# A change to a kernel

A Trainium2 kernel in raw Bass. Each change is traced through the code before it is run; then its result is given, and at the end why.

## The inputs

From the reference program:

~~~python
D_MODEL = 1024
BATCH = 1
SEQ = 512
DEPTH = 1
PLE_DIM = 256
ATTN_WIDTH = D_MODEL // 2
DIFF_HEADS = 4
DIFF_HEAD_DIM = ATTN_WIDTH // DIFF_HEADS // 2
CONV_WIDTH = D_MODEL // 2
CONV_KERNEL = 31
N_EXPERTS = 32
TOP_K = 4
EXPERT_FF = D_MODEL
SWIGLU_ALPHA = 1.702
SWIGLU_LIMIT = 7.0
Q_BLOCK = 128
MOE_BLOCK = 128
EPS = 1e-5
IN_COLS = 3 * ATTN_WIDTH + 2 * CONV_WIDTH + 2 * D_MODEL
kernel_name = "hybrid_diffattn_conformer_moe_ple"
_drawn_inputs = setup_inputs
def setup_inputs(seed: int = 0) -> dict:
    key = jax.random.key(seed)
    ks = iter(jax.random.split(key, 32))
    def nrm(shape, fan_in):
        return jax.random.normal(next(ks), shape, jnp.float32) * (fan_in ** -0.5)
    def gain(shape):
        return 1.0 + 0.02 * jax.random.normal(next(ks), shape, jnp.float32)
    def small(shape, s=0.02):
        return s * jax.random.normal(next(ks), shape, jnp.float32)
    L, D, E, F = DEPTH, D_MODEL, N_EXPERTS, EXPERT_FF
    return {
        "x": jax.random.normal(next(ks), (BATCH, SEQ, D), jnp.float32),
        "p": jax.random.normal(next(ks), (DEPTH, BATCH, SEQ, PLE_DIM), jnp.float32),
        "g_mix": gain((L, D)),
        "w_in": nrm((L, D, IN_COLS), D),
        "lambda_q1": small((L, DIFF_HEAD_DIM), 0.1),
        "lambda_k1": small((L, DIFF_HEAD_DIM), 0.1),
        "lambda_q2": small((L, DIFF_HEAD_DIM), 0.1),
        "lambda_k2": small((L, DIFF_HEAD_DIM), 0.1),
        "g_subln": gain((L, 2 * DIFF_HEAD_DIM)),
        "w_attn_out": nrm((L, ATTN_WIDTH, D), ATTN_WIDTH),
        "w_dw": nrm((L, CONV_KERNEL, CONV_WIDTH), CONV_KERNEL),
        "b_dw": small((L, CONV_WIDTH)),
        "g_conv_ln": gain((L, CONV_WIDTH)),
        "b_conv_ln": small((L, CONV_WIDTH)),
        "w_conv_out": nrm((L, CONV_WIDTH, D), CONV_WIDTH),
        "w_o": nrm((L, D, D), D),
        "g_ffn": gain((L, D)),
        "w_router": nrm((L, D, E), D),
        "b_router": small((L, E), 0.01),
        "w_gate_up": nrm((L, E, D, 2 * F), D),
        "b_gate_up": small((L, E, 2 * F)),
        "w_down": nrm((L, E, F, D), F),
        "b_down": small((L, E, D)),
        "w_ple": nrm((L, PLE_DIM, D), PLE_DIM),
        "g_ple": gain((L, D)),
        "w_ple_gate": nrm((L, D, D), D),
        "g_final": gain((D,)),
    }
def setup_inputs(seed=0):
    import zlib
    import numpy as np
    out = dict(_drawn_inputs(seed))
    spreads = {}
    factors = {'b_conv_ln': 3.356,
     'b_gate_up': 6.061,
     'b_down': 6.936,
     'g_ple': 131.88,
     'g_final': 22.187,
     'g_conv_ln': 2.7,
     'g_subln': 2.771}
    for name, (base, spread) in spreads.items():
        noise = np.random.default_rng([zlib.crc32(name.encode()), seed]).standard_normal(out[name].shape)
        drawn = base * np.exp(spread * noise) if base else spread * noise
        out[name] = __import__('jax').numpy.asarray(drawn.astype(out[name].dtype))
    for name, factor in factors.items():
        out[name] = (out[name] * factor).astype(out[name].dtype)
    return out
~~~

## The kernel

This version passes the check below. Parts that the changes do not touch are left out, as marked.

~~~python
from contextlib import ExitStack
# ... lines 2 to 7 stand in the diff
ACT = mybir.ActivationFunctionType
AX_X = mybir.AxisListType.X
P = 128
BANK = 512
EPS = 1e-5
NEG = -1e30
SLOTS = 6
BT = P
def trunk_layer(nc, x, p, g_mix, w_in, lambda_q1, lambda_k1, lambda_q2, lambda_k2, g_subln,
# ... lines 17 to 19 left out
    S, D = x.shape[1], x.shape[2]
    AW = w_attn_out.shape[1]
    CW = w_conv_out.shape[1]
    PLE = p.shape[3]
    E = w_router.shape[2]
    F = w_down.shape[2]
    TAPS = w_dw.shape[1]
    HD = g_subln.shape[1]
    H = AW // HD
    QD = HD // 2
    TOP = 4
    TB = S // P
    KD = D // P
    FT = F // P
    CT = CW // P
    PAD = TAPS - 1
    ZW = S + PAD + 2
    MAXB = S * TOP // BT + E
# ... lines 38 to 43 stand in the diff
    out_t = out.rearrange("a (t q) d -> q (a t) d", q=P)
    u_rows = nc.dram_tensor("u_rows", (S, D), F32, kind="Internal").ap()
    sum_rows = nc.dram_tensor("sum_rows", (S + BT, D), F32, kind="Internal").ap()
# ... lines 47 to 60 left out
    uses = [len([i for i in range(len(dense)) if i % SLOTS == s]) for s in range(SLOTS)]
    with ExitStack() as ctx:
        def sb(name, shape, dt=F32):
            return ctx.enter_context(nc.sbuf_tensor(name, shape, dt))
        def sem(name):
            return ctx.enter_context(nc.semaphore(name))
# ... lines 67 to 77 stand in the diff
        uT = UT[:, :].rearrange("p (k s) -> p k s", k=KD)
# ... lines 79 to 85 stand in the diff
        pple = R1[:, :].rearrange("p (t d) -> p t d", t=TB)
        v_sb = R2[:, 0:2048].rearrange("p (t n) -> p t n", t=TB)
        z = R2[:, 2048:2048 + CT * ZW].rearrange("p (t s) -> p t s", t=CT)
        C0 = 2048 + CT * ZW
        conv = R2[:, C0:C0 + 2048].rearrange("p (t s) -> p t s", t=CT)
        u_tok = R2[:, 0:4096].rearrange("p (t d) -> p t d", t=TB)
        ex = R4[:, 0:2048].rearrange("p (b c k) -> p b c k", b=2, c=2)
        a_T = R4[:, 2048:3072].rearrange("p (b s) -> p b s", b=2)
        sg = R4[:, 3072:5120].rearrange("p (t s) -> p t s", t=4)
        junk = R4[:, 0:D]
# ... lines 96 to 106 stand in the diff
            q0 += n
            return R2[:, q0 - n:q0]
        lg = rt(TB * E).rearrange("p (t e) -> p t e", t=TB)
# ... lines 110 to 115 left out
        oh_j = UT[:, 0:16 * BT].rearrange("p (t k j) -> p t k j", t=TB, k=TOP)
        oh_r = R2[:, 0:16 * 3 * MAXB].rearrange("p (t k a b) -> p t k a b", t=TB, k=TOP, a=3)
        ident = sb("ident", [P, P])
        ones = sb("ones", [P, P])
        before = sb("before", [P, P])
        cmask = sb("cmask", [P, P])
        iota = sb("iota", [P, BT])
        tokid = sb("tokid", [P, TB])
# ... lines 124 to 131 stand in the diff
        rs = sb("rs", [P, TB])
        rr = sb("rr", [P, TB])
        oss = sb("oss", [P, TB, H])
# ... lines 135 to 166 left out
        from_tab = sb("from_tab", [BT, MAXB], I32)
        to_tab = sb("to_tab", [BT, MAXB], I32)
        from_c = sb("from_c", [BT, 1], I32)
        to_c = sb("to_c", [BT, 1], I32)
        gate_c = sb("gate_c", [BT, 1])
# ... lines 172 to 176 left out
        ring_in = [sem(f"ring_in{s}") for s in range(SLOTS)]
# ... lines 178 to 188 left out
        setup_out = sem("setup_out")
# ... lines 190 to 239 left out
        ple_out = sem("ple_out")
        u_stored = sem("u_stored")
        sum_stored = sem("sum_stored")
# ... lines 243 to 250 stand in the diff
        sig_ready = sem("sig_ready")
# ... lines 252 to 258 stand in the diff
        h2_in = sem("h2_in")
        pg = sem("pg")
        pg_sig = sem("pg_sig")
# ... lines 262 to 268 stand in the diff
                      "ple": (ple_mm, 8)}
        block = ctx.enter_context(nc.Block())
        def slot_of(name):
# ... lines 272 to 278 left out
        GUC, DNC = 4, 2
# ... lines 280 to 286 left out
        def chunk_slot(c):
            return flat(ring[:, c, :], 8 if c < GUC else 4)
        @block.sync
        def _(sp):
            sp.dma_start(x_sb, x_t).then_inc(x_in, 16)
            for i, (name, src) in enumerate(dense):
                if i >= SLOTS:
                    sp.wait_ge(*multiplied[dense[i - SLOTS][0]])
                k = src.shape[1]
                n = k * src.shape[2]
                sp.dma_start(flat(slot_of(name)[:, 0:n], k), src).then_inc(ring_in[i % SLOTS], 16)
                if name == "wo1":
                    sp.wait_ge(branch, KD)
                    sp.dma_start(x_sb, x_t).then_inc(x_again, 16)
                if name == "ple":
                    sp.dma_start(p_sb, p_t).then_inc(p_in, 16)
            for c in range(SLOTS):
                lies = max(i for i in range(len(dense)) if i % SLOTS == c)
                sp.wait_ge(*multiplied[dense[lies][0]])
                sp.dma_start(chunk_slot(c), expert_chunk(0, c)).then_inc(ring_in[c], 16)
            sp.wait_ge(tables, 1)
            with sp.Fori(1, E) as e:
# ... lines 309 to 321 stand in the diff
            for t in range(TB):
                sp.wait_ge(out_ready, t + 1)
                sp.dma_start(out_t[:, t, :], u_tok[:, t, :]).then_inc(out_stored, 16)
            sp.wait_ge(out_stored, 16 * TB)
        @block.gpsimd
        def _(pool):
            n = 0
            def link(ins):
                nonlocal n
                n += 1
                ins.then_inc(pool_step, 1)
                pool.wait_ge(pool_step, n)
# ... lines 334 to 355 left out
            nc.gpsimd.dma_start(sum_rows[S:S + BT, :], y_sb).then_inc(sum_stored, 16)
            pool.wait_ge(sum_stored, 16)
            pool.wait_ge(base_ready, 2 * TB)
            nc.gpsimd.dma_start(sum_rows[0:S, :].rearrange("(t q) d -> q t d", q=P), x_sb)\
                .then_inc(sum_stored, 16)
            pool.wait_ge(u_stored, 16)
            pool.wait_ge(tables, 1)
            total = pool.value_load(starti[0:1, E:E + 1], min_val=1, max_val=MAXB - 1)
            link(nc.gpsimd.tensor_copy(from_c[:, :], from_tab[:, 0:1]))
# ... lines 365 to 385 stand in the diff
                                             in_=y_sb, in_offset=None, compute_op=ALU.add)\
                    .then_inc(scattered, 16)
                pool.wait_ge(scattered, (b + 1) * 16)
                nc.gpsimd.sem_inc(y_free, 1)
            pool.wait_ge(gathered, (total + 1) * 16)
        @block.scalar
        def _(act):
            n = 0
            def link(ins):
                nonlocal n
                n += 1
                ins.then_inc(act_step, 1)
                act.wait_ge(act_step, n)
            def row(v):
                return v.rearrange("(a n) -> a n", a=1) if len(v.shape) == 1 else v
            def load(dst, src):
                act.dma_start(dst, src).then_inc(small_in, 16)
            act.dma_start(gB[0][:, :], g_mix.to_broadcast([P, D])).then_inc(gains_in[0], 16)
            act.dma_start(gB[1][:, :], g_ffn.to_broadcast([P, D])).then_inc(gains_in[1], 16)
            load(R1[0:TAPS, 0:512], w_dw.rearrange("l j c -> (l j) c"))
# ... lines 406 to 412 stand in the diff
            load(b_rt[:, :], b_router.to_broadcast([P, E]))
            load(w_rt[:, :, :], w_router.rearrange("l (k q) e -> q (l k) e", q=P))
            act.wait_ge(consts, 9)
# ... lines 416 to 418 left out
            nc.scalar.activation(rs[:, :], ss[:, :], ACT.Sqrt, bias=epsc[:, 0:1], scale=1.0 / D)\
                .then_inc(roots, 1)
            for t in range(TB):
                for h in range(2):
                    act.wait_ge(turned, 2 * t + h + 1)
                    nc.scalar.activation(uT[:, 4 * h:4 * h + 4, t * P:(t + 1) * P],
                                         ps[:, 4 + (2 * t + h) % 4, :].rearrange("p (k s) -> p k s", k=4),
                                         ACT.Copy).then_inc(turned_out, 1)
            act.wait_ge(zpad0, 1)
            for i in range(20):
# ... lines 429 to 431 left out
                if j == 0:
                    ins = nc.scalar.activation(z[:, t, PAD:PAD + S], src, ACT.Copy)
                elif j == 1:
# ... lines 435 to 441 stand in the diff
                    ins = nc.scalar.activation(kT[:, t, :], src, ACT.Copy)
                else:
                    ins = nc.scalar.activation(v_sb[:, t, :], src, ACT.Copy)
                ins.then_inc(proj_out, 1)
            nc.scalar.activation(lame[:, :], lam2[:, :], ACT.Exp).then_inc(lam_exp, 1)
            def exps(i):
# ... lines 448 to 451 left out
                for c in range(2):
                    nc.scalar.activation(ex[:, i % 2, c, 0:w], ps[:, 4 + 2 * (i % 2) + c, 0:w], ACT.Exp,
                                         bias=nmx[:, i % 2, c:c + 1],
                                         accum_out=den[:, i % 2, c:c + 1]).then_inc(exped, 1)
            def turned_a(i):
# ... lines 457 to 460 left out
                nc.scalar.activation(a_T[:, i % 2, 0:w], ps[:, i % 2, 0:w], ACT.Copy).then_inc(a_out, 1)
            def results(i):
                h, t = i // TB, i % TB
                act.wait_ge(pv, i + 1)
                nc.scalar.activation(o_tok[:, t, h * HD:(h + 1) * HD], ps[:, 2, (i % 4) * P:(i % 4 + 1) * P],
                                     ACT.Copy).then_inc(o_cp, 1)
# ... lines 467 to 478 left out
            act.wait_ge(conv_c, CT)
# ... lines 480 to 485 left out
            nc.scalar.activation(ors[:, :, :], oss[:, :, :], ACT.Sqrt, bias=epsc[:, 1:2],
                                 scale=1.0 / (HD * (1.0 - LAM_INIT) ** 2)).then_inc(o_root, 1)
            for t in range(CT):
                act.wait_ge(conv_n, t + 1)
                nc.scalar.activation(sg[:, t, :], conv[:, t, :], ACT.Sigmoid,
                                     bias=cvec[:, t, TAPS + 2:TAPS + 3],
                                     scale=cvec[:, t, TAPS + 1:TAPS + 2]).then_inc(conv_ready, 1)
            for h in range(H):
                act.wait_ge(o_turned, h + 1)
                nc.scalar.activation(o_T[:, h, :], ps[:, h, :], ACT.Copy).then_inc(o_out, 1)
# ... lines 496 to 503 left out
            act.wait_ge(m_ready, KD)
            for t in range(TB):
                act.wait_ge(h1_half, 2 * t + 2)
                link(nc.scalar.activation(junk, x_sb[:, t, :], ACT.Square, accum_out=ss[:, t:t + 1]))
                nc.scalar.activation(rs[:, t:t + 1], ss[:, t:t + 1], ACT.Sqrt, bias=epsc[:, 0:1],
                                     scale=1.0 / D).then_inc(roots, 1)
                for h in range(2):
                    act.wait_ge(turned, 8 + 2 * t + h + 1)
                    nc.scalar.activation(uT[:, 4 * h:4 * h + 4, t * P:(t + 1) * P],
                                         ps[:, 4 + (2 * t + h) % 4, :].rearrange("p (k s) -> p k s", k=4),
                                         ACT.Copy).then_inc(turned_out, 1)
            act.dma_start(gB[0][:, :], g_ple.to_broadcast([P, D])).then_inc(gains_in[0], 16)
# ... lines 516 to 521 stand in the diff
                act.wait_ge(ptr, k + 1)
                nc.scalar.activation(pT[:, k, :], ps[:, 2 + k, :], ACT.Copy).then_inc(pT_out, 1)
            for i in range(2 * TB):
                act.wait_ge(ple_mm, i + 1)
                nc.scalar.activation(pple[:, i // 2, (i % 2) * 512:(i % 2 + 1) * 512], ps[:, 4 + i % 2, :],
                                     ACT.Copy).then_inc(ple_out, 1)
# ... lines 528 to 550 stand in the diff
                link(nc.scalar.activation(junk, x_sb[:, t, :], ACT.Square, accum_out=ss[:, t:t + 1]))
            nc.scalar.activation(rs[:, :], ss[:, :], ACT.Sqrt, bias=epsc[:, 0:1], scale=1.0 / D)\
                .then_inc(roots, 1)
            for t in range(TB):
                for h in range(2):
                    act.wait_ge(turned, 16 + 2 * t + h + 1)
                    nc.scalar.activation(uT[:, 4 * h:4 * h + 4, t * P:(t + 1) * P],
                                         ps[:, 4 + (2 * t + h) % 4, :].rearrange("p (k s) -> p k s", k=4),
                                         ACT.Copy).then_inc(turned_out, 1)
            for i in range(2 * TB):
# ... lines 561 to 563 left out
                nc.scalar.activation(sg[:, i % 4, :], ps[:, i % 4, :], ACT.Sigmoid).then_inc(pg_sig, 1)
            for t in range(TB):
                act.wait_ge(h3_half, 2 * t + 2)
                link(nc.scalar.activation(junk, x_sb[:, t, :], ACT.Square, accum_out=ss[:, t:t + 1]))
                nc.scalar.activation(rs[:, t:t + 1], ss[:, t:t + 1], ACT.Sqrt, bias=epsc[:, 0:1],
                                     scale=1.0 / D).then_inc(roots, 1)
        @block.vector
        def _(dve):
            n = 0
            def link(ins):
                nonlocal n
                n += 1
                ins.then_inc(dve_step, 1)
                dve.wait_ge(dve_step, n)
            def norm(src, dst, g):
                for t in range(TB):
                    nc.vector.scalar_tensor_tensor(dst[:, t, :], src[:, t, :], rr[:, t:t + 1], g[:, :],
                                                   ALU.mult, ALU.mult).then_inc(normed, 1)
            dve.wait_ge(roots, 1)
            dve.wait_ge(gains_in[0], 16)
            link(nc.vector.reciprocal(rr[:, :], rs[:, :]))
            norm(x_sb, x_sb, gB[0])
# ... lines 586 to 593 stand in the diff
            for t in range(CT):
# ... lines 595 to 601 stand in the diff
                                        cvec[:, t, TAPS:TAPS + 1], ALU.mult, ALU.add).then_inc(conv_tap, 1)
            with dve.Fori(1, TAPS) as j:
                for t in range(CT):
                    dve.wait_ge(conv_tap, j * CT + (t + 1 - CT))
                    nc.vector.scalar_tensor_tensor(conv[:, t, :], z[:, t, bass.ds(j, S)],
                                                   cvec[:, t, bass.ds(j, 1)], conv[:, t, :],
                                                   ALU.mult, ALU.add).then_inc(conv_tap, 1)
            dve.wait_ge(conv_tap, TAPS * CT)
# ... lines 610 to 623 left out
            def mix(i):
# ... lines 625 to 630 left out
                nc.vector.scalar_tensor_tensor(ex[:, b, 0, 0:w], ex[:, b, 1, 0:w], nrl[:, b:b + 1],
                                               ex[:, b, 0, 0:w], ALU.mult, ALU.add).then_inc(mixed, 1)
# ... lines 633 to 646 left out
            for t in range(CT):
                nc.vector.tensor_tensor(conv[:, t, :], conv[:, t, :], ex[:, 0, 1, :], ALU.mult).then_inc(conv_n, 1)
# ... lines 649 to 655 left out
            for t in range(CT):
# ... lines 657 to 659 left out
                nc.vector.tensor_tensor(conv[:, t, :], conv[:, t, :], sg[:, t, :], ALU.mult).then_inc(conv_out, 1)
            for k in range(KD):
# ... lines 662 to 666 left out
                nc.vector.tensor_tensor(mT[:, k, :], mT[:, k, :], sg[:, k % 2, :], ALU.add).then_inc(m_ready, 1)
            dve.wait_ge(x_again, 16)
            dve.wait_ge(gains_in[1], 16)
            for t in range(TB):
                for h in range(2):
# ... lines 672 to 674 left out
                    nc.vector.tensor_tensor(xs, xs, ps[:, i % 4, :], ALU.add).then_inc(h1_half, 1)
                dve.wait_ge(roots, 1 + t + 1)
                link(nc.vector.reciprocal(rr[:, t:t + 1], rs[:, t:t + 1]))
                nc.vector.scalar_tensor_tensor(u_tok[:, t, :], x_sb[:, t, :], rr[:, t:t + 1], gB[1][:, :],
                                               ALU.mult, ALU.mult).then_inc(normed, 1)
# ... lines 680 to 732 left out
            link(nc.vector.tensor_tensor(oh_j.rearrange("p t k j -> p (t k) j"),
                                         iota[:, :].unsqueeze(1).to_broadcast([P, nj, BT]),
                                         slf[:, 0, :].unsqueeze(2).to_broadcast([P, nj, BT]), ALU.is_equal))
            link(nc.vector.tensor_tensor(oh_r[:, :, :, 2, :].rearrange("p t k b -> p (t k) b"),
                                         iota[:, 0:MAXB].unsqueeze(1).to_broadcast([P, nj, MAXB]),
                                         slf[:, 1, :].unsqueeze(2).to_broadcast([P, nj, MAXB]), ALU.is_equal))
            link(nc.vector.tensor_tensor(oh_r[:, :, :, 1, :].rearrange("p t k b -> p (t k) b"),
                                         oh_r[:, :, :, 2, :].rearrange("p t k b -> p (t k) b"),
                                         gate[:, :, :].rearrange("p t k -> p (t k)").unsqueeze(2)
                                         .to_broadcast([P, nj, MAXB]), ALU.mult))
# ... lines 743 to 748 stand in the diff
            link(nc.vector.tensor_copy(gate_tab[:, :], tab[:, 1, :]))
            link(nc.vector.tensor_scalar(inval, tab[:, 2, :], -1.0, 1.0, ALU.mult, ALU.add))
            link(nc.vector.scalar_tensor_tensor(tabf[:, 1, :], inval, spare[:, 0:1], tabf[:, 0, :],
                                                ALU.mult, ALU.add))
            link(nc.vector.tensor_copy(from_tab[:, :], tabf[:, 0, :]))
            nc.vector.tensor_copy(to_tab[:, :], tabf[:, 1, :]).then_inc(tables, 1)
            for i in range(2 * TB):
                dve.wait_ge(bdn, i + 1)
# ... lines 757 to 791 stand in the diff
            norm(x_sb, u_tok, gB[0])
            dve.wait_ge(gains_in[1], 32)
            for i in range(2 * TB):
# ... lines 795 to 797 left out
                link(nc.vector.tensor_tensor(sg[:, i % 4, :], sg[:, i % 4, :], pple[:, t, sl], ALU.mult))
                nc.vector.tensor_tensor(x_sb[:, t, sl], x_sb[:, t, sl], sg[:, i % 4, :], ALU.add)\
                    .then_inc(h3_half, 1)
            for t in range(TB):
# ... lines 802 to 804 left out
                nc.vector.scalar_tensor_tensor(u_tok[:, t, :], x_sb[:, t, :], rr[:, t:t + 1], gB[1][:, :],
                                               ALU.mult, ALU.mult).then_inc(out_ready, 1)
        @block.tensor
        def _(pe):
            def mm(o, a, b, start, stop, **kw):
                return nc.tensor.matmul(o, a, b, start=start, stop=stop, **kw)
            def arrived(name):
                i = at[name]
                pe.wait_ge(ring_in[i % SLOTS], 16 * (i // SLOTS + 1))
            def turn_rows(src, i):
                t, h = i // 2, i % 2
                for k in range(4):
                    last = nc.tensor.transpose(ps[:, 4 + i % 4, k * P:(k + 1) * P],
                                               src[:, t, (4 * h + k) * P:(4 * h + k + 1) * P], ident[:, :])
                last.then_inc(turned, 1)
            def weights(name, k):
                n = 8 if k == KD else k
                return flat(slot_of(name)[:, 0:n * (4096 // n)], n)
# ... lines 823 to 834 stand in the diff
                    pe.wait_ge(normed, i // 2 + 1)
                if i >= 4:
# ... lines 837 to 843 stand in the diff
                    arrived(name)
                if i >= 4:
                    pe.wait_ge(proj_out, i - 3)
                w = weights(name, KD)
                for k in range(KD):
                    cs = slice((i % 4) * P, (i % 4 + 1) * P)
                    if name == "v":
                        last = mm(ps[:, i % 4, :], uT[:, k, cs], w[:, k, :], k == 0, k == KD - 1)
# ... lines 852 to 883 left out
            for i in range(NI + 2):
                if i < NI:
                    score(i)
                if i == 2:
                    pe.wait_ge(conv_tap, TAPS * CT)
# ... lines 889 to 895 left out
            pe.wait_ge(conv_sq, CT)
# ... lines 897 to 919 left out
            for k in range(KD):
# ... lines 921 to 925 left out
                if k == 0:
                    pe.wait_ge(o_out, H)
                    pe.wait_ge(conv_out, CT)
# ... lines 929 to 951 left out
            pe.wait_ge(m_ready, KD)
# ... lines 953 to 1001 left out
            for i in range(2 * TB):
# ... lines 1003 to 1005 left out
                mm(ps[:, 2 + h, :], gdT[:, t * P:(t + 1) * P], b_dn[:, h * 512:(h + 1) * 512], True, True)\
# ... lines 1007 to 1010 left out
            def turn_x():
                for k in range(KD):
# ... lines 1013 to 1055 stand in the diff
                if i >= 4:
                    pe.wait_ge(turned_out, 16 + i - 3)
                turn_rows(u_tok, i)
            pe.wait_ge(turned_out, 24)
            for i in range(2 * TB):
                t, h = i // 2, i % 2
                if i < 2:
                    pe.wait_ge(ring_in[h], 16 * (uses[h] + E + 1))
# ... lines 1064 to 1087 left out
~~~

## The check

Each version is built for the chip and then run in the instruction-level simulator with its race detector on. The run must end, and the outputs must be finite and agree with the reference within bounds. A version can fail by a data race, a semaphore race, a deadlock, NaN or inf, wrong values, a read of memory that it has not written, or a refusal by the build. The simulator fills memory that was never written with NaN and refuses most reads of bytes that still belong to an earlier tile. The race detector takes semaphore waits and drains, with what follows from them, as order. Queue order serves between TensorE's matmuls and transposes, except in the row-tile case below; on another engine it does not order a compute instruction's write after an earlier compute instruction's read, whatever the distance. It also counts as data races, when nothing orders them, two engines on one PSUM bank and 32-partition quadrant, reads included; two matmuls from different row tiles of one tiling mode into one bank and quadrant; and two Pool instructions in which different Q7 cores both read or both write the same 16 partitions, the cores being counted from each operand's start partition. A wait on an engine's compute instruction covers its earlier compute instructions. Most reads of SBUF or PSUM bytes last written under another tensor's name are refused, padding included.

## Change 1, to the kernel above

~~~diff
--- before.py
+++ after.py
@@ -2,6 +2,7 @@
 import concourse.bass as bass
 from concourse import mybir
 F32 = mybir.dt.float32
+F32R = mybir.dt.float32r
 I32 = mybir.dt.int32
 U32 = mybir.dt.uint32
 ALU = mybir.AluOpType
@@ -38,6 +39,7 @@
     SCALE = float(QD) ** -0.5
     LAM_INIT = 0.2
     ALPHA, LIMIT = 1.702, 7.0
+    NB, KP = 4, 2
     assert (S, D, AW, CW, E, F, H) == (512, 1024, 512, 512, 32, 1024, 4) and TB == 4
     x_t = x.rearrange("a (t q) d -> q (a t) d", q=P)
     p_t = p.rearrange("l a (t q) d -> q (l a t) d", q=P)
@@ -67,11 +69,15 @@
         ps = ctx.enter_context(nc.psum_tensor("ps", [P, 8, BANK], F32))
         ring = sb("ring", [P, SLOTS, 4096])
         X = sb("X", [P, TB * D])
-        UT = sb("UT", [P, KD * S])
         R1 = sb("R1", [P, 4096])
-        R2 = sb("R2", [P, 2048 + CT * ZW + 2048])
-        R4 = sb("R4", [P, 5120])
         gB = [sb("gB0", [P, D]), sb("gB1", [P, D])]
+        RW = 2048 + CT * ZW + 2048
+        with ExitStack() as first_use:
+            UT, R2, R4 = (first_use.enter_context(nc.sbuf_tensor(name, [P, w], F32)) for name, w in
+                          (("UT", KD * S),
+                           ("R2", RW),
+                           ("R4", 5120)))
+        UTr, R2r, R4r = sb("UTr", [P, KD * S], F32R), sb("R2r", [P, RW], F32R), sb("R4r", [P, 5120], F32R)
         x_sb = X[:, :].rearrange("p (t d) -> p t d", t=TB)
         o_tok = X[:, 0:2048].rearrange("p (t d) -> p t d", t=TB)
         o_T = X[:, 2048:4096].rearrange("p (h s) -> p h s", h=H)
@@ -79,7 +85,6 @@
         qT = R1[:, 0:2048].rearrange("p (h s) -> p h s", h=H)
         kT = R1[:, 2048:4096].rearrange("p (h s) -> p h s", h=H)
         vecs = R1[0:TAPS + 3, 0:512]
-        bgu = R1[:, 512:1024].rearrange("p (a n) -> p a n", a=2)
         lamb = R1[:, 1024:1280].rearrange("p (a n) -> p a n", a=4)
         lprod = R1[:, 1280:1408].rearrange("p (a n) -> p a n", a=2)
         mT = R1[:, :].rearrange("p (k s) -> p k s", k=KD)
@@ -96,11 +101,15 @@
         xg = R4[0:BT, 0:1024]
         b_dn = R4[0:E, 0:1024]
         y_sb = R4[0:BT, 1024:2048]
-        xT = R4[:, 2048:3072].rearrange("p (k n) -> p k n", k=KD)
-        hT = R4[:, 3072:4096].rearrange("p (k n) -> p k n", k=FT)
-        gl_b = R4[:, 4096:5120].rearrange("p (b t g n) -> p b t g n", b=2, t=2, g=2)
-        gate_b, lin_b, sig_b, lg_b = (R2[:, 4096 + 512 * i:4608 + 512 * i].rearrange("p (b t n) -> p b t n", b=2, t=2)
-                                      for i in range(4))
+        x_hi = R4r[:, 2048:3072]
+        x_lo = R4r[:, 3072:4096]
+        hT = R4[:, 4096:5120].rearrange("p (k n) -> p k n", k=FT)
+        bgu = R4[0:2 * E, 3072:5120]
+        bgu_parts = R2r[0:2 * E, 4096:6144]
+        w_hi = R2r[:, 0:4096].rearrange("p (b k n) -> p b k n", b=NB, k=KP)
+        w_lo = UTr[:, 0:4096].rearrange("p (b k n) -> p b k n", b=NB, k=KP)
+        gate_b, lin_b, sig_b, lg_b, h_tok = (X[:, 512 * i:512 * (i + 1)].rearrange("p (b n) -> p b n", b=2)
+                                             for i in range(5))
         q0 = C0
         def rt(n):
             nonlocal q0
@@ -124,8 +133,12 @@
         spare = sb("spare", [BT, 1])
         gsub = sb("gsub", [P, HD])
         cvec = sb("cvec", [P, CT, TAPS + 3])
-        bias = sb("bias", [P, E, FT, 2])
-        bias_e = sb("bias_e", [P, FT, 2])
+        eye2 = sb("eye2", [2 * E, E])
+        own = sb("own", [2 * E, 2, E])
+        bounds = sb("bounds", [2 * E, 2])
+        sel2 = sb("sel2", [2 * E, 2, MAXB])
+        sel_tab = sb("sel_tab", [2 * E, MAXB])
+        sel_c = sb("sel_c", [2 * E, P], F32R)
         b_rt = sb("b_rt", [P, E])
         w_rt = sb("w_rt", [P, KD, E])
         ss = sb("ss", [P, TB])
@@ -243,8 +256,21 @@
         gathered = sem("gathered")
         scattered = sem("scattered")
         cols_ready = sem("cols_ready")
+        from_ready = sem("from_ready")
+        to_ready = sem("to_ready")
         x_turned = sem("x_turned")
-        xT_ready = sem("xT_ready")
+        x_hi_ready = sem("x_hi_ready")
+        hi_ready = sem("hi_ready")
+        lo_ready = sem("lo_ready")
+        piece_used = sem("piece_used")
+        bgu_in = sem("bgu_in")
+        bgu_hi = sem("bgu_hi")
+        bgu_split = sem("bgu_split")
+        sel_ready = sem("sel_ready")
+        x_split = sem("x_split")
+        down_in = sem("down_in")
+        h_turned = sem("h_turned")
+        hT_ready = sem("hT_ready")
         gu_done = sem("gu_done")
         gu_read = sem("gu_read")
         gate_ready = sem("gate_ready")
@@ -252,7 +278,6 @@
         h_ready = sem("h_ready")
         dve_block = sem("dve_block")
         down_done = sem("down_done")
-        y_read = sem("y_read")
         y_ready = sem("y_ready")
         y_free = sem("y_free")
         passed = {"pe": sem("pe_passed"), "pool": sem("pool_passed")}
@@ -262,7 +287,8 @@
         h3_half = sem("h3_half")
         out_ready = sem("out_ready")
         out_stored = sem("out_stored")
-        SMALL = 12 * 16
+        SMALL = 11 * 16
+        PC = KD // KP
         multiplied = {"conv_a": (proj, 4), "conv_g": (proj, 8), "q": (proj, 12), "k": (proj, 16), "v": (proj, 20),
                       "ga0": (gates, 4), "gb0": (gates, 4), "ga1": (gates, 8), "gb1": (gates, 8),
                       "ao": (branch, 8), "co": (branch, 8), "wo0": (wo_done, 7), "wo1": (wo_done, 8),
@@ -309,13 +335,13 @@
                 first = sp.value_load(starti[0:1, bass.ds(e, 1)], min_val=1, max_val=MAXB - 1)
                 for c in range(SLOTS):
                     if c < GUC:
-                        sp.wait_ge(gu_done, first * GUC + (c + 1))
+                        sp.wait_ge(lo_ready, first * (GUC * PC) + (c + 1) * PC)
                     else:
                         sp.wait_ge(down_done, first * DNC + (c + 1 - GUC))
                     sp.dma_start(chunk_slot(c), expert_chunk(e, c)).then_inc(ring_in[c], 16)
             total = sp.value_load(starti[0:1, E:E + 1], min_val=1, max_val=MAXB - 1)
             for c in range(2):
-                sp.wait_ge(gu_done, total * GUC + (c + 1))
+                sp.wait_ge(lo_ready, total * (GUC * PC) + (c + 1) * PC)
                 sp.dma_start(flat(ring[:, c, :], KD), cols(w_pg_v, c)).then_inc(ring_in[c], 16)
             sp.wait_ge(y_free, total + 1)
             sp.dma_start(x_sb, sum_rows[0:S, :].rearrange("(t q) d -> q t d", q=P)).then_inc(h2_in, 16)
@@ -365,21 +391,27 @@
             nc.gpsimd.indirect_dma_start(out=xg, out_offset=None, in_=u_rows[:, :],
                                          in_offset=bass.IndirectOffsetOnAxis(ap=from_c[:, 0:1], axis=0))\
                 .then_inc(gathered, 16)
+            nc.gpsimd.memset(gate_c[:, :], 0.0).then_inc(cols_ready, 1)
+            nc.gpsimd.tensor_copy(sel_c[:, :], sel_tab[:, 0:1].to_broadcast([2 * E, P])).then_inc(sel_ready, 1)
             pool.wait_ge(sum_stored, 32)
             nc.gpsimd.sem_inc(y_free, 1)
             with pool.Fori(0, total) as b:
                 pool.wait_ge(gathered, (b + 1) * 16)
                 pool.wait_ge(x_turned, b + 1)
-                nc.gpsimd.tensor_copy(from_c[:, :], from_tab[:, bass.ds(b + 1, 1)]).then_inc(cols_ready, 1)
-                pool.wait_ge(cols_ready, b * 3 + 1)
+                nc.gpsimd.tensor_copy(from_c[:, :], from_tab[:, bass.ds(b + 1, 1)]).then_inc(from_ready, 1)
+                pool.wait_ge(from_ready, b + 1)
                 nc.gpsimd.sem_inc(passed["pool"], 1)
                 nc.gpsimd.indirect_dma_start(out=xg, out_offset=None, in_=u_rows[:, :],
                                              in_offset=bass.IndirectOffsetOnAxis(ap=from_c[:, 0:1], axis=0))\
                     .then_inc(gathered, 16)
-                nc.gpsimd.tensor_copy(to_c[:, :], to_tab[:, bass.ds(b, 1)]).then_inc(cols_ready, 1)
+                pool.wait_ge(y_ready, b * 2 + 2)
                 nc.gpsimd.tensor_copy(gate_c[:, :], gate_tab[:, bass.ds(b, 1)]).then_inc(cols_ready, 1)
-                pool.wait_ge(cols_ready, b * 3 + 3)
-                pool.wait_ge(y_ready, (b + 1) * 2)
+                nc.gpsimd.tensor_copy(to_c[:, :], to_tab[:, bass.ds(b, 1)]).then_inc(to_ready, 1)
+                pool.wait_ge(gu_done, b * GUC + GUC)
+                nc.gpsimd.tensor_copy(sel_c[:, :], sel_tab[:, bass.ds(b + 1, 1)].to_broadcast([2 * E, P]))\
+                    .then_inc(sel_ready, 1)
+                pool.wait_ge(to_ready, b + 1)
+                pool.wait_ge(y_ready, b * 2 + 4)
                 nc.gpsimd.sem_inc(passed["pool"], 1)
                 nc.gpsimd.indirect_dma_start(out=sum_rows[:, :],
                                              out_offset=bass.IndirectOffsetOnAxis(ap=to_c[:, 0:1], axis=0),
@@ -406,7 +438,6 @@
             load(R1[TAPS:TAPS + 1, 0:512], b_dw)
             load(R1[TAPS + 1:TAPS + 2, 0:512], g_conv_ln)
             load(R1[TAPS + 2:TAPS + 3, 0:512], b_conv_ln)
-            load(bgu, b_gate_up.rearrange("l e (i n) -> (l e i) n", i=FT).rearrange("(a r) n -> r a n", a=2))
             for j, v in enumerate((lambda_q1, lambda_k1, lambda_q2, lambda_k2)):
                 load(lamb[:, j, :], v.to_broadcast([P, QD]))
             load(gsub[:, :], g_subln.to_broadcast([P, HD]))
@@ -435,7 +466,7 @@
                     ins = nc.scalar.activation(sg[:, t, :], src, ACT.Sigmoid)
                 elif j == 2:
                     if t == 0:
-                        act.wait_ge(setup_out, 2)
+                        act.wait_ge(setup_out, 1)
                         act.wait_ge(lam_dot, 1)
                     ins = nc.scalar.activation(qT[:, t, :], src, ACT.Copy, scale=SCALE)
                 elif j == 3:
@@ -516,6 +547,9 @@
             act.wait_ge(normed, 2 * TB)
             act.dma_start(gB[1][:, :], row(g_final).to_broadcast([P, D])).then_inc(gains_in[1], 16)
             act.dma_start(b_dn, b_down.rearrange("l e d -> (l e) d")).then_inc(bdn_in, 16)
+            for a in range(2):
+                act.dma_start(bgu[a * E:(a + 1) * E, :], b_gate_up.rearrange("l e n -> (l e) n"))\
+                    .then_inc(bgu_in, 16)
             act.wait_ge(top_ready, 1)
             nc.scalar.activation(ge[:, :, :], gd[:, :, :], ACT.Exp).then_inc(gexp, 1)
             for k in range(PLE // P):
@@ -528,23 +562,55 @@
             act.wait_ge(gd_turned, 1)
             nc.scalar.activation(gdT, ps[0:E, 6, :], ACT.Copy).then_inc(gdT_out, 1)
             act.wait_ge(tables, 1)
-            total = act.value_load(starti[0:1, E:E + 1], min_val=1, max_val=MAXB - 1)
-            with act.Fori(0, total) as b:
-                act.wait_ge(x_turned, b + 1)
-                nc.scalar.activation(xT, ps[:, 4:6, :].rearrange("p a (k n) -> p (a k) n", n=BT), ACT.Copy)\
-                    .then_inc(xT_ready, 1)
-                for c in range(GUC):
-                    act.wait_ge(gate_ready, b * GUC + c + 1)
-                    nc.scalar.activation(sig_b[:, c % 2], gate_b[:, c % 2], ACT.Sigmoid, scale=ALPHA)\
-                        .then_inc(sig_ready, 1)
-                act.wait_ge(cols_ready, b * 3 + 3)
+            act.wait_ge(bgu_in, 32)
+            nc.scalar.activation(bgu_parts, bgu, ACT.Copy).then_inc(bgu_hi, 1)
+            def results_out(b, more=0):
+                act.wait_ge(cols_ready, b + 1)
                 act.wait_ge(y_free, b + 1)
-                act.wait_ge(down_done, b * DNC + 2 * DNC)
+                act.wait_ge(down_done, b * DNC + DNC)
                 for h in range(2):
                     nc.scalar.activation(y_sb[:, h * 512:(h + 1) * 512], ps[0:BT, 6 + h, :], ACT.Copy,
                                          scale=gate_c[:, 0:1]).then_inc(y_ready, 1)
-                act.wait_ge(y_ready, b * 2 + 2)
-                nc.scalar.sem_inc(y_read, 2)
+            with act.Fori(0, E) as e:
+                first = act.value_load(starti[0:1, bass.ds(e, 1)], min_val=0, max_val=MAXB - 1)
+                end = act.value_load(starti[0:1, bass.ds(e + 1, 1)], min_val=1, max_val=MAXB - 1)
+                with act.Fori(first, end) as b:
+                    def hi(p):
+                        c = p // PC
+                        if p % PC == 0:
+                            act.wait_ge(ring_in[c], (e + (uses[c] + 1)) * 16)
+                        act.wait_ge(piece_used, b * (GUC * PC) + (p + 1))
+                        nc.scalar.activation(w_hi[:, p % NB], chunk_slot(c)[:, p % PC * KP:(p % PC + 1) * KP, :],
+                                             ACT.Copy).then_inc(hi_ready, 1)
+                    def hT_out(c):
+                        act.wait_ge(h_turned, b * GUC + (c + 3))
+                        nc.scalar.activation(hT[:, 2 * c:2 * c + 2, :],
+                                             ps[:, 2 + c % 2, 0:2 * BT].rearrange("p (k n) -> p k n", k=2),
+                                             ACT.Copy).then_inc(hT_ready, 1)
+                    act.wait_ge(x_turned, b + 1)
+                    nc.scalar.activation(x_hi, ps[:, 4:6, :].rearrange("p a n -> p (a n)"), ACT.Copy)\
+                        .then_inc(x_hi_ready, 1)
+                    for p in range(PC):
+                        hi(p)
+                    results_out(b)
+                    for c in range(GUC):
+                        if c < GUC - 1:
+                            for p in range(PC * (c + 1), PC * (c + 2)):
+                                hi(p)
+                                if c >= 1 and p % PC == 1:
+                                    hT_out(c - 1)
+                        else:
+                            hT_out(c - 1)
+                            act.wait_ge(ring_in[GUC], (e + (uses[GUC] + 1)) * 16)
+                            nc.scalar.sem_inc(down_in, 1)
+                        act.wait_ge(gate_ready, b * GUC + c + 1)
+                        nc.scalar.activation(sig_b[:, c % 2], gate_b[:, c % 2], ACT.Sigmoid, scale=ALPHA)\
+                            .then_inc(sig_ready, 1)
+                    hT_out(GUC - 1)
+                    act.wait_ge(ring_in[GUC + 1], (e + (uses[GUC + 1] + 1)) * 16)
+                    nc.scalar.sem_inc(down_in, 1)
+            total = act.value_load(starti[0:1, E:E + 1], min_val=1, max_val=MAXB - 1)
+            results_out(total)
             act.wait_ge(h2_in, 16)
             act.wait_ge(x_turned, total + 1)
             for t in range(TB):
@@ -586,8 +652,7 @@
             dve.wait_ge(setup_tr, 1)
             nc.vector.tensor_copy(cvec[:, :, :], ps[:, 0, 0:CT * (TAPS + 3)].rearrange("p (t j) -> p t j", t=CT))\
                 .then_inc(setup_out, 1)
-            nc.vector.tensor_copy(bias[:, :, :, :].rearrange("p (a e) i g -> p a g (e i)", a=2),
-                                  ps[:, 1, :].rearrange("p (a g r) -> p a g r", a=2, g=2)).then_inc(setup_out, 1)
+            link(nc.vector.tensor_tensor(eye2[:, :], ident[0:2 * E, 0:E], ident[0:2 * E, E:2 * E], ALU.add))
             dve.wait_ge(small_in, SMALL)
             link(nc.vector.tensor_tensor(lprod, lamb[:, 0:4:2, :], lamb[:, 1:4:2, :], ALU.mult))
             nc.vector.tensor_reduce(lam2[:, :], lprod, AX_X, ALU.add).then_inc(lam_dot, 1)
@@ -595,7 +660,7 @@
                 dve.wait_ge(proj_out, CT + t + 1)
                 nc.vector.tensor_tensor(z[:, t, PAD:PAD + S], z[:, t, PAD:PAD + S], sg[:, t, :], ALU.mult)\
                     .then_inc(z_ready, 1)
-            dve.wait_ge(setup_out, 2)
+            dve.wait_ge(setup_out, 1)
             for t in range(CT):
                 dve.wait_ge(z_ready, t + 1)
                 nc.vector.tensor_scalar(conv[:, t, :], z[:, t, 0:S], cvec[:, t, 0:1],
@@ -743,6 +808,13 @@
             for t in range(TB):
                 nc.vector.tensor_scalar(oh_r[:, t, :, 0, :], oh_r[:, t, :, 2, :], tokid[:, t:t + 1], None, ALU.mult)\
                     .then_inc(onehots, 1)
+            link(nc.vector.tensor_tensor(own[:, 0, :], startf[0:2 * E, 0:E], eye2[:, :], ALU.mult))
+            link(nc.vector.tensor_tensor(own[:, 1, :], startf[0:2 * E, 1:E + 1], eye2[:, :], ALU.mult))
+            link(nc.vector.tensor_reduce(bounds[:, :], own[:, :, :], AX_X, ALU.add))
+            for a in range(2):
+                link(nc.vector.tensor_scalar(sel2[:, a, :], iota[0:2 * E, 0:MAXB], bounds[:, a:a + 1], None,
+                                             ALU.is_ge))
+            link(nc.vector.tensor_tensor(sel_tab[:, :], sel2[:, 0, :], sel2[:, 1, :], ALU.subtract))
             dve.wait_ge(table, 1)
             tab = ps[0:BT, 7, 0:3 * MAXB].rearrange("p (a b) -> p a b", a=3)
             link(nc.vector.tensor_copy(tabf[:, 0, :], tab[:, 0, :]))
@@ -757,35 +829,46 @@
                 xs = x_sb[:, i // 2, (i % 2) * 512:(i % 2 + 1) * 512]
                 nc.vector.tensor_tensor(xs, xs, ps[:, 2 + i % 2, :], ALU.add).then_inc(base_ready, 1)
             dve.wait_ge(tables, 1)
-            nc.vector.sem_inc(gu_read, GUC)
-            with dve.Fori(0, E) as e:
-                first = dve.value_load(starti[0:1, bass.ds(e, 1)], min_val=0, max_val=MAXB - 1)
-                last = dve.value_load(starti[0:1, bass.ds(e + 1, 1)], min_val=1, max_val=MAXB - 1)
-                nc.vector.tensor_copy(bias_e[:, :, :], bias[:, bass.ds(e, 1), :, :]
-                                      .rearrange("p a i g -> p (a i) g")).then_inc(setup_out, 1)
-                with dve.Fori(first, last) as b:
-                    for c in range(GUC):
-                        o = c % 2
-                        dve.wait_ge(gu_done, b * GUC + (c + 1 + GUC))
-                        if c == 0:
-                            dve.wait_ge(setup_out, e + 3)
-                        g4 = ps[:, c, 0:4 * BT].rearrange("p (t g n) -> p t g n", t=2, g=2)
-                        nc.vector.tensor_tensor(gl_b[:, o], g4,
-                                                bias_e[:, 2 * c:2 * c + 2, :].unsqueeze(3)
-                                                .to_broadcast([P, 2, 2, BT]), ALU.add).then_inc(gu_read, 1)
-                        dve.wait_ge(gu_read, b * GUC + (c + 1 + GUC))
-                        nc.vector.tensor_scalar(gate_b[:, o], gl_b[:, o, :, 0, :], LIMIT, None, ALU.min)\
-                            .then_inc(gate_ready, 1)
-                        nc.vector.tensor_scalar(lin_b[:, o], gl_b[:, o, :, 1, :], LIMIT, -LIMIT, ALU.min, ALU.max)\
-                            .then_inc(dve_block, 1)
-                        dve.wait_ge(gate_ready, b * GUC + c + 1)
-                        dve.wait_ge(dve_block, b * (2 * GUC) + 2 * c + 1)
-                        nc.vector.scalar_tensor_tensor(lg_b[:, o], lin_b[:, o], 1.0, gate_b[:, o],
-                                                       ALU.add, ALU.mult).then_inc(dve_block, 1)
-                        dve.wait_ge(dve_block, b * (2 * GUC) + 2 * c + 2)
-                        dve.wait_ge(sig_ready, b * GUC + c + 1)
-                        nc.vector.tensor_tensor(hT[:, 2 * c:2 * c + 2, :], lg_b[:, o], sig_b[:, o], ALU.mult)\
-                            .then_inc(h_ready, 1)
+            nc.vector.sem_inc(gu_read, 2)
+            nc.vector.sem_inc(lo_ready, GUC * PC)
+            dve.wait_ge(bgu_hi, 1)
+            nc.vector.tensor_tensor(bgu_parts[E:2 * E, :], bgu[E:2 * E, :], bgu_parts[E:2 * E, :].bitcast(F32),
+                                    ALU.subtract).then_inc(bgu_split, 1)
+            total = dve.value_load(starti[0:1, E:E + 1], min_val=1, max_val=MAXB - 1)
+            with dve.Fori(0, total) as b:
+                def lo(p):
+                    c = p // PC
+                    dve.wait_ge(hi_ready, b * (GUC * PC) + (p + 1))
+                    nc.vector.tensor_tensor(w_lo[:, p % NB], chunk_slot(c)[:, p % PC * KP:(p % PC + 1) * KP, :],
+                                            w_hi[:, p % NB].bitcast(F32), ALU.subtract).then_inc(lo_ready, 1)
+                lo(0)
+                dve.wait_ge(x_hi_ready, b + 1)
+                dve.wait_ge(bgu_split, 1)
+                nc.vector.tensor_tensor(x_lo, ps[:, 4:6, :].rearrange("p a n -> p (a n)"), x_hi.bitcast(F32),
+                                        ALU.subtract).then_inc(x_split, 1)
+                for p in range(1, PC):
+                    lo(p)
+                dve.wait_ge(sum_stored, 32)
+                for c in range(GUC):
+                    o = c % 2
+                    if c < GUC - 1:
+                        for p in range(PC * (c + 1), PC * (c + 2)):
+                            lo(p)
+                    dve.wait_ge(gu_done, b * GUC + (c + 1))
+                    g2 = ps[0:BT, c % 2, :].rearrange("p (n g) -> p g n", g=2)
+                    nc.vector.tensor_scalar(gate_b[:, o], g2[:, 0, :], LIMIT, None, ALU.min)\
+                        .then_inc(gate_ready, 1)
+                    nc.vector.tensor_scalar(lin_b[:, o], g2[:, 1, :], LIMIT, -LIMIT, ALU.min, ALU.max)\
+                        .then_inc(gu_read, 1)
+                    dve.wait_ge(gate_ready, b * GUC + c + 1)
+                    dve.wait_ge(gu_read, b * GUC + (c + 3))
+                    nc.vector.scalar_tensor_tensor(lg_b[:, o], lin_b[:, o], 1.0, gate_b[:, o],
+                                                   ALU.add, ALU.mult).then_inc(dve_block, 1)
+                    dve.wait_ge(dve_block, b * GUC + (c + 1))
+                    dve.wait_ge(sig_ready, b * GUC + (c + 1))
+                    dve.wait_ge(h_turned, b * GUC + (c + 1))
+                    nc.vector.tensor_tensor(h_tok[:, o], lg_b[:, o], sig_b[:, o], ALU.mult)\
+                        .then_inc(h_ready, 1)
             dve.wait_ge(roots, 1 + TB + 1)
             dve.wait_ge(gains_in[0], 32)
             link(nc.vector.reciprocal(rr[:, :], rs[:, :]))
@@ -823,12 +906,8 @@
             pe.wait_ge(consts, 9)
             pe.wait_ge(small_in, SMALL)
             for t in range(CT):
-                nc.tensor.transpose(ps[:, 0, t * (TAPS + 3):(t + 1) * (TAPS + 3)],
-                                    vecs[:, t * P:(t + 1) * P], ident[0:TAPS + 3, 0:TAPS + 3])
-            for a in range(2):
-                for g in range(2):
-                    last = nc.tensor.transpose(ps[:, 1, (2 * a + g) * P:(2 * a + g + 1) * P],
-                                               bgu[:, a, g:2 * P:2], ident[:, :])
+                last = nc.tensor.transpose(ps[:, 0, t * (TAPS + 3):(t + 1) * (TAPS + 3)],
+                                           vecs[:, t * P:(t + 1) * P], ident[0:TAPS + 3, 0:TAPS + 3])
             last.then_inc(setup_tr, 1)
             for i in range(2 * TB):
                 if i % 2 == 0:
@@ -837,7 +916,7 @@
                     pe.wait_ge(turned_out, i - 3)
                 turn_rows(x_sb, i)
             pe.wait_ge(turned_out, 8)
-            pe.wait_ge(setup_out, 2)
+            pe.wait_ge(setup_out, 1)
             for i in range(20):
                 name = ("conv_a", "conv_g", "q", "k", "v")[i // 4]
                 if i % 4 == 0:
@@ -1013,43 +1092,65 @@
                     last = nc.tensor.transpose(ps[:, 4 + k // 4, (k % 4) * BT:(k % 4 + 1) * BT],
                                                xg[:, k * P:(k + 1) * P], ident[:, :])
                 last.then_inc(x_turned, 1)
-            nc.tensor.sem_inc(y_read, 2)
-            nc.tensor.sem_inc(gu_done, GUC)
+            nc.tensor.sem_inc(piece_used, NB)
+            nc.tensor.sem_inc(h_turned, 2)
+            nc.tensor.sem_inc(hT_ready, 2)
             nc.tensor.sem_inc(down_done, DNC)
             pe.wait_ge(gathered, 16)
             turn_x()
-            with pe.Fori(0, E) as e:
-                first = pe.value_load(starti[0:1, bass.ds(e, 1)], min_val=0, max_val=MAXB - 1)
-                end = pe.value_load(starti[0:1, bass.ds(e + 1, 1)], min_val=1, max_val=MAXB - 1)
-                with pe.Fori(first, end) as b:
-                    pe.wait_ge(xT_ready, b + 1)
-                    for c in range(GUC):
-                        pe.wait_ge(ring_in[c], (e + (uses[c] + 1)) * 16)
-                        pe.wait_ge(gu_read, b * GUC + (c + 1))
-                        w = chunk_slot(c)
-                        for tg in range(4):
-                            t, g = tg // 2, tg % 2
-                            for j in range(KD):
-                                last = mm(ps[:, c, tg * BT:(tg + 1) * BT],
-                                          w[:, j, t * 2 * P + g:(t + 1) * 2 * P:2], xT[:, j, :],
-                                          j == 0, j == KD - 1)
-                        last.then_inc(gu_done, 1)
-                    for c in range(2):
-                        pe.wait_ge(ring_in[GUC + c], (e + (uses[GUC + c] + 1)) * 16)
-                        w = chunk_slot(GUC + c)
-                        for j in range(4):
-                            i = 4 * c + j
-                            if i % 2 == 0:
-                                pe.wait_ge(h_ready, b * GUC + (i // 2 + 1))
-                            for k in range(2):
-                                if i == 0 and k == 0:
-                                    pe.wait_ge(y_read, b * 2 + 2)
-                                last = mm(ps[:, 6 + k, :], hT[:, i, :], w[:, j, k * BANK:(k + 1) * BANK],
-                                          i == 0, i == FT - 1)
+            pe.wait_ge(bgu_split, 1)
+            x_hi3 = x_hi.rearrange("p (k n) -> p k n", k=KD)
+            x_lo3 = x_lo.rearrange("p (k n) -> p k n", k=KD)
+            total = pe.value_load(starti[0:1, E:E + 1], min_val=1, max_val=MAXB - 1)
+            with pe.Fori(0, total) as b:
+                def turn_h(c):
+                    pe.wait_ge(h_ready, b * GUC + (c + 1))
+                    pe.wait_ge(hT_ready, b * GUC + (c + 1))
+                    nc.tensor.sem_inc(passed["pe"], 1)
+                    for k in range(2):
+                        last = nc.tensor.transpose(ps[:, 2 + c % 2, k * BT:(k + 1) * BT],
+                                                   h_tok[:, c % 2, k * P:(k + 1) * P], ident[:, :])
+                    last.then_inc(h_turned, 1)
+                for c in range(GUC):
+                    o = ps[:, c % 2, :]
+                    for p in range(PC * c, PC * (c + 1)):
+                        pe.wait_ge(lo_ready, b * (GUC * PC) + (p + 1 + GUC * PC))
+                        if p == 0:
+                            pe.wait_ge(x_split, b + 1)
+                        if p % PC == 0:
+                            pe.wait_ge(gu_read, b * GUC + (c + 1))
+                        for j in range(KP):
+                            k = p % PC * KP + j
+                            mm(o, x_hi3[:, k, :], w_hi[:, p % NB, j, :], k == 0, False)
+                            mm(o, x_lo3[:, k, :], w_hi[:, p % NB, j, :], False, False)
+                            last = mm(o, x_hi3[:, k, :], w_lo[:, p % NB, j, :], False, False)
+                        last.then_inc(piece_used, 1)
+                    if c == 0:
+                        pe.wait_ge(sel_ready, b + 1)
+                    mm(o, sel_c[:, :], bgu_parts[:, c * 512:(c + 1) * 512], False, True).then_inc(gu_done, 1)
+                    if c >= 1:
+                        turn_h(c - 1)
+                def down(i):
+                    c = i // 4
+                    if i % 4 == 0:
+                        pe.wait_ge(down_in, b * DNC + (c + 1))
+                    if i % 2 == 0:
+                        pe.wait_ge(hT_ready, b * GUC + (i // 2 + 3))
+                    if i == 0:
+                        pe.wait_ge(y_ready, b * 2 + 2)
+                    w = chunk_slot(GUC + c)
+                    for k in range(2):
+                        last = mm(ps[:, 6 + k, :], hT[:, i, :], w[:, i % 4, k * BANK:(k + 1) * BANK],
+                                  i == 0, i == FT - 1)
+                    if i % 4 == 3:
                         last.then_inc(down_done, 1)
-                    pe.wait_ge(gathered, (b + 2) * 16)
-                    nc.tensor.sem_inc(passed["pe"], 1)
-                    turn_x()
+                for i in range(FT):
+                    down(i)
+                    if i == 1:
+                        turn_h(GUC - 1)
+                        pe.wait_ge(gathered, (b + 2) * 16)
+                        nc.tensor.sem_inc(passed["pe"], 1)
+                        turn_x()
             for i in range(2 * TB):
                 if i % 2 == 0:
                     pe.wait_ge(normed, 2 * TB + i // 2 + 1)
~~~

### Trace

1. Hunks in order.
- Names: `F32R`, `NB, KP = 4, 2`.
- SBUF: `UT`, `R2`, `R4` are allocated, released, and the same three widths taken again as `UTr`, `R2r`, `R4r` in F32R.
- Views: `bgu` moves from R1 to R4 3072:5120. New are `x_hi`, `x_lo`, `bgu_parts`, `w_hi`, `w_lo`. `gate_b` to `lg_b` move into X, and `h_tok` is new there.
- Tensors: `bias` and `bias_e` go; `eye2`, `own`, `bounds`, `sel2`, `sel_tab`, `sel_c` come.
- Semaphores: about fifteen added; `xT_ready` and `y_read` removed. `SMALL` becomes 11*16 and `PC` is 4.
- SP: chunk refills wait on `lo_ready` in place of `gu_done`.
- Pool: `memset` of `gate_c`, copies of `sel_c`, reordered column copies, later `y_ready` counts.
- ACT: `bgu` load moved, `hi` pieces, `hT_out`, `results_out`.
- DVE: `eye2`, the selector table, `lo` pieces, token-major gating.
- PE: three-term matmuls, bias matmul, `turn_h`, `down`.

2. Setup counts. The remaining `load` calls are four rows into R1, four lambdas, `gsub`, `b_rt` and `w_rt`: 11, which equals the new `SMALL`. `setup_out` now has one increment, and all three printed waits on it ask for 1. `ident` reaches DVE through `setup_tr`, which follows PE's `consts` wait. These agree.

3. Is the space still enough? Per partition the removed `bias` and `bias_e` are 2048 + 64 = 2112 bytes. The new tensors are 128 + 256 + 8 + 384 + 192 + 512 = 1480. The F32R trio replaces a released trio of equal widths, so usage falls.

4. Is any byte read under another name? `x_hi` and `x_lo` are written and read through R4r; `hT` and `bgu` through R4; `w_hi` and `bgu_parts` through R2r; `w_lo` through UTr. The final `u_tok` is wholly rewritten under R2 by `norm` before PE turns it, and `uT` under UT before its matmuls. No mixed read appears in the printed lines.

5. Bias selector. `eye2[r, e]` is 1 where r is e or 32+e, so `bounds` gets start and end of expert r mod 32. `sel_tab` is their step difference over MAXB = 16 + 32 = 48 columns. Pool's last column is `b + 1` = total, at most 47. Rows 0:32 of `bgu_parts` hold the rounded half and rows 32:64 the remainder, and both DVE inputs of that subtraction start at partition 32. Legal and in range.

6. Does the early `bgu_parts` write hit live tables? It covers R2 columns 4096:6144 on 64 partitions, while the `rt` tables begin at C0 = 2048 + 4*544 = 4224. ACT waits only on `tables` and `bgu_in` before it, and PE may still be reading `gdT` for the base matmuls. Where `gdT` lies is in left-out lines, so this stays open and cannot carry the verdict.

7. Ring hand-over. `lo_ready` starts at 16. For an expert whose first block is f, SP waits for `f*16 + (c+1)*4`. Blocks 0 to f-1 through chunk c give 16 + (f-1)*16 + (c+1)*4, the same number. Each `lo` waits on `hi_ready`, so both readers of the chunk have finished.

8. Piece rotation. `piece_used` starts at 4. `hi(0)` asks for 1 and `hi(4)` for 5, which PE supplies after piece 0. In a middle block b = 10, `hi(0)` asks for 161, while 4 + 160 = 164 is reached when block 9 is finished. PE's `lo_ready` wait for piece 0 is b*16 + 17, which is what `lo(0)` produces. No cycle here.

9. X as scratch. DVE waits for `sum_stored` 32 before its first write to `gate_b`, so the base rows have left X. ACT's `sig_b` follows `gate_ready`. That holds.

10. Output hand-over, first block. `results_out(0)` waits for `cols_ready` 1 (the memset), `y_free` 1 (Pool's increment after `sum_stored` 32) and `down_done` 2 (PE's initial `DNC`). All are supplied. It writes zeros, given finite old data in banks 6 and 7, and lifts `y_ready` to 2. PE's first `down(0)` waits for `y_ready` 2, so it proceeds.

11. Pool trip b = 0: `pool.wait_ge(y_ready, b * 2 + 2)` is met by 2, and `gate_c` takes column 0, making `cols_ready` 2. `gu_done` 4 comes from PE's four chunks. Then comes `pool.wait_ge(y_ready, b * 2 + 4)`, that is 4. Only after it come the scatter, the wait `scattered` 16, and `nc.gpsimd.sem_inc(y_free, 1)`, which would lift `y_free` from 1 to 2.

12. Who lifts `y_ready` to 4? Only `results_out` increments it in the changed code, two per call, so the second call is needed: `results_out(1)`, run by ACT in block 1. Its waits are `cols_ready` 2 (met), `act.wait_ge(y_free, b + 1)` = 2, and `down_done` 4.

13. Question: can `y_free` reach 2 before `results_out(1)` runs? Its printed increments are one before Pool's loop and one at the end of each trip. The second is behind `y_ready` 4, which is behind `results_out(1)`, which is behind `y_free` 2. The circle is closed.

14. Might an increment in left-out lines break it? SP's `sp.wait_ge(y_free, total + 1)` matches exactly one initial increment plus one per trip. In the old code ACT's `y_free` wait of b + 1 and Pool's `y_ready` wait of (b+1)*2 protect `y_sb` only if `y_free` starts with one and `y_ready` with none. So a hidden extra is excluded by the passing version. The shift of results by one call raised Pool's count by two, but ACT's `y_free` count was left asking for a scatter of the very result it has yet to write.

15. Do other engines dodge the stop? After the initial turn and block 0's `turn_x`, PE begins block 1 and runs until `down(0)`, which waits for `y_ready` 4. ACT stands inside `results_out(1)` after `hi(3)`, so `hi(4)` is never issued, DVE waits for `hi_ready`, and PE stops even earlier, at piece 4. SP waits on refills and later `y_free`. Were there only one block, `results_out(total)` with total = 1 would meet the same pair, so the stop does not depend on routing.

16. Weighing. The circle between ACT's `y_free` 2 and Pool's `y_ready` 4 is certain on every schedule, at the second output call. The possible overlap of `bgu_parts` with `gdT` in step 6 would be a data race met earlier, but its address is unseen. Operand rules, space and the other counts checked gave nothing. The forecast is that the run stops with the engines waiting on one another.

Verdict before the run: it deadlocks (chance of passing: 4 in 100).

### Result

The version deadlocked.

~~~text
DeadlockException: Deadlock detected!
simulate(): machine quiescent with 6 timeline(s) still parked — deadlock:
  Core 0: ACT waits for PL, PL waits for ACT.
  The program has branches, so an instruction said to be still to come may never run.
  Core 0: ACT is stuck at I-3104 (FusedRegOps, just before kernel.py:572): y_free (Sem203) is 1 and must be >= 2. PL I-294 (EventSemaphore, just after kernel.py:416) would add 1, but comes 3 instructions after I-289, where PL is stuck.
  Core 0: PL is stuck at I-289 (EventSemaphore, just before kernel.py:416): y_ready (Sem202) is 2 and must be >= 4. ACT I-753 (Activation, kernel.py:572) adds 1 on each pass of its loop, and ACT is stuck in that loop at I-3104; 3 more instructions would add to it.
  Core 0: SP is stuck at I-3083 (FusedRegOps, just before kernel.py:341): lo_ready (Sem185) is 36 and must be >= 40. DVE I-1580 (TensorTensor, kernel.py:842) adds 1 on each pass of its loop, and DVE is stuck in that loop at I-1602; 15 more instructions would add to it.
  Core 0: DVE is stuck at I-1602 (TensorTensor, kernel.py:842): hi_ready (Sem184) is 20 and must be >= 21. ACT I-733 (Activation, kernel.py:583) adds 1 on each pass of its loop, and ACT is stuck in that loop at I-3104; 15 more instructions would add to it.
  Core 0: PE is stuck at I-2767 (RegisterAlu, just before kernel.py:893): lo_ready (Sem185) is 36 and must be >= 37. DVE I-1580 (TensorTensor, kernel.py:842) adds 1 on each pass of its loop, and DVE is stuck in that loop at I-1602; 15 more instructions would add to it.
~~~

## Trying a fix

Step 13 found it: ACT's results_out(1) asks y_free >= 2 and has 1; PL asks y_ready >= 4 and has 2. A constant wait for y_free 1 guards the zero-fill's read of y_sb; cols_ready b + 1 already follows the scatter two calls back.

~~~diff
--- before.py
+++ after.py
@@ -567,5 +567,5 @@
             def results_out(b, more=0):
                 act.wait_ge(cols_ready, b + 1)
-                act.wait_ge(y_free, b + 1)
+                act.wait_ge(y_free, 1)
                 act.wait_ge(down_done, b * DNC + DNC)
                 for h in range(2):
~~~

For call k of at least 1, cols_ready k + 1 comes from Pool trip k - 1, issued after trip k - 2 waited for its scatter, so y_sb is free and y_ready can reach 4. SP still waits for every scatter through total + 1. The chief risk is a hidden race, such as the early bgu_parts write over table bytes that PE may still read; the printed counts otherwise close. Chance of passing: 77 in 100.

The patched version passed the check.

The run confirms the cure, in the simulator and not on a chip; the doubt about `bgu_parts` met no reported race. No overlap is given up, but the guard now rests on Pool's order. "the scatter two calls back" needs care: `cols_ready` b + 1 follows the scatter of Pool trip b - 2, and that scatter stores the result of call b - 1, the last one written to `y_sb`. Before call 1 there is no scatter to wait for, and `y_free` 1 covers the zero-fill. Counting b, with one opening wait for 1, is another place; untested.

## Why change 1 failed

The deciding rule comes from the code and the message: two waits never end when each stands before an increment that the other cannot do without. Before the change, ACT's `y_free` wait in trip b needed only the scatters through trip b - 1, and Pool's `y_ready` wait in trip b needed only the output calls through trip b. A chip would hang too, since the Trainium skill's page on debugging hangs lists unsatisfiable semaphore waits as a cause; not run.

The trace in hindsight. The trace's forecast was right; steps 11 to 13 decided it.

Step 6 is false in "ACT waits only on `tables` and `bgu_in` before it": `act.wait_ge(gd_turned, 1)` and the `ple_mm` waits also precede the write, though none printed shows the base matmuls finished. Its doubt about `gdT` rested on left-out lines; the patched version keeps that write and met no reported race.

Step 15 says PE "runs until `down(0)`", then corrects itself: PE stops at piece 4 of block 1, whose wait is for 1*16 + 5 + 16 = 37. Step 14 inferred that no hidden increment exists; the message's `y_free` value confirms it.

To carry over. When a pipelined output step moves one iteration later and its consumer's wait count rises to match, recompute the buffer-free count that the producer waits for, its initial credit and the final wait, by running the first two trips by hand.
